# A change to a kernel

A Trainium2 kernel in Tile for eight cores. Each change is traced through the code before it is run; then its result is given, and at the end why.

## The inputs

From the reference program:

~~~python
D_MODEL = 1024
BATCH = 1
SEQ = 1024
DEPTH = 1
HEAD_DIM = 64
NSA_HEADS = 8
NSA_KV_HEADS = 2
NSA_GROUP = NSA_HEADS // NSA_KV_HEADS
CMP_BLOCK = 32
CMP_STRIDE = 16
CMP_HIDDEN = 256
SLC_BLOCK = 64
N_SELECT = 16
WINDOW = 512
NSA_Q_BLOCK = 64
N_BRANCH = 3
CONV_CHANNELS = 256
CONV_WIDTH = 31
GLA_HEADS = 4
GLA_KEY_DIM = 128
GLA_VALUE_DIM = 256
GLA_GATE_RANK = 16
GLA_TAU = 16.0
GLA_CHUNK = 64
REL_BUCKETS = 32
REL_MAX_DIST = 128
D_FF = -(-8 * D_MODEL // (3 * 256)) * 256
PLE_DIM = 256
EPS = 1e-6
NEG = -1e30
BIG = 1e30
D_MIX = NSA_HEADS * HEAD_DIM + CONV_CHANNELS + GLA_VALUE_DIM
IN_SPLITS = (
    NSA_HEADS * HEAD_DIM,
    NSA_KV_HEADS * HEAD_DIM, NSA_KV_HEADS * HEAD_DIM,
    NSA_KV_HEADS * HEAD_DIM, NSA_KV_HEADS * HEAD_DIM,
    NSA_KV_HEADS * HEAD_DIM, NSA_KV_HEADS * HEAD_DIM,
    NSA_HEADS * N_BRANCH,
    2 * CONV_CHANNELS,
    GLA_KEY_DIM, GLA_KEY_DIM, GLA_VALUE_DIM,
    GLA_GATE_RANK,
    GLA_VALUE_DIM,
)
D_IN = sum(IN_SPLITS)
~~~

## The kernel

This version passes the check below. Parts that the changes do not touch are left out, as marked.

~~~python
import math
import numpy as np
import ml_dtypes
import concourse.bass as bass
import concourse.tile as tile
from concourse import mybir
BF = mybir.dt.bfloat16
F32 = mybir.dt.float32
ACT = mybir.ActivationFunctionType
OP = mybir.AluOpType
AX = mybir.AxisListType
ALL8 = ("core_a", "core_b", "hbm")
GROUPS = [list(range(8))]
EPS = 1e-6
NEG = -1e30
# ... lines 16 to 33 left out
def _consts():
    bf = ml_dtypes.bfloat16
    i = np.arange(128)
    ident = (i[:, None] == i[None, :]).astype(np.float32)
    j128 = (i[:, None] + i[None, :] == 127).astype(np.float32)
    j63 = (i[:, None] + i[None, :] == 62).astype(np.float32)
    wk = np.where(i[None, :] >= i[:, None], NEG, 0.0)
# ... lines 41 to 43 left out
    cb = np.concatenate([ident, j128, j63, wk, wq, tri], axis=1).astype(bf)
    lo = (same & (i[:, None] > i[None, :])).astype(np.float32)
    cf = np.concatenate([tri / 16.0, lo / 16.0], axis=1).astype(np.float32)
    d = np.arange(2048) - 1023
    b = _bucket(d)
    oh = np.zeros((33, 2048), np.float32)
# ... lines 50 to 58 left out
def kernel(tc, ins, outs):
    nc = tc.nc
    V, S, P, T, Y = nc.vector, nc.scalar, nc.gpsimd, nc.tensor, nc.sync
    cb_np, cf_np, oh_np, ind_np = _consts()
    cb_d = nc.inline_tensor(cb_np, name="c_bf")
    cf_d = nc.inline_tensor(cf_np, name="c_f32")
    oh_d = nc.inline_tensor(oh_np, name="c_oh")
    ind_d = nc.inline_tensor(ind_np, name="c_ind")
    w3 = ins["w_in"][0].rearrange("(k p) c -> p k c", p=128)
    out = outs[0]
    vtab = nc.dram_tensor("vtab", [2048], BF)
    es = ExitStack()
    es.enter_context(tc.manual_schedule())
    main = es.enter_context(tc.tile_pool(name="main", bufs=1))
    wk = es.enter_context(tc.tile_pool(name="wk", bufs=2))
    wts = es.enter_context(tc.tile_pool(name="wts", bufs=1))
    psn = [tc.tile_pool(name="psA", bufs=8, space=bass.MemoryType.PSUM)]
    psp = [psn[0].__enter__()]
    def next_psum(name, last=False):
        psn[0].__exit__(None, None, None)
        psn[0] = tc.tile_pool(name=name, bufs=8, space=bass.MemoryType.PSUM, reuse_waits="tile")
        psp[0] = es.enter_context(psn[0]) if last else psn[0].__enter__()
# ... lines 81 to 91 stand in the diff
        t = wts.tile(shape, BF, tag="w", bufs=NW, name=name)
        Y.dma_start(out=t[:], in_=src)
        return t
    def colsrc(nm, c0, n):
        return ins[nm][0].rearrange("(k p) c -> p k c", p=128)[:, :, c0:c0 + n]
# ... lines 97 to 103 stand in the diff
            mm(pw[:], zw[:, 0:128], zw[:], True, True, True)
    xown = main.tile([128, 1024], BF, name="xown")
    Y.dma_start(out=xown[:], in_=ins["x"][0])
    vecA = main.tile([128, 128], BF, name="vecA")
    V.memset(vecA[:], 0.0)
    S.dma_start(out=vecA[0:8, :], in_=ins["mix_norm_g"][0].rearrange("(a b) -> a b", b=128))
    cb = main.tile([128, 768], BF, name="cb")
# ... lines 111 to 127 stand in the diff
    V.memset(rel[:], 1.0)
# ... lines 129 to 142 stand in the diff
        V.tensor_scalar(t[:], sumsq, scale, EPS, OP.mult, OP.add)
        r = wk.tile([128, w], F32, tag="rr%d" % w, bufs=4, name="rr")
        P.tensor_tensor(r[:], t[:], mhalf[:, 0:w], OP.pow)
        return r
    KV = at_.tile([128, 2, 8, 128], BF, name="KV")
    QK = at_.tile([128, 3, 8, 128], BF, name="QK")
    Vsw = at_.tile([128, 8, 134], BF, name="Vsw")
    HR = at_.tile([64, 8, 64], BF, name="HR")
    GA = at_.tile([128, 8, 65], F32, name="GA")
# ... lines 152 to 163 stand in the diff
        shared_outs=[KV[:], QK[0:64], Vsw[:], HR[:], GA[:], HH[:, 1:9], RN[:]])
    col = col_cm.__enter__()
    sems = list(col.sems)
    def xch(k, o, i, acquire, **kw):
        inc = col.remote_dma_broadcast_einops(o, i, remote_sem=sems[k], **kw)
        col.wait_inc(sems[k], inc, acquire=[acquire])
# ... lines 170 to 176 stand in the diff
    P.dma_start(out=vecs[32:64, 64:128], in_=ins["cmp_pos_v"][0])
    P.dma_start(out=vecs[0:1, 0:32], in_=ins["cmp_b1_k"][0:1, :])
    P.dma_start(out=vecs[0:1, 32:64], in_=ins["cmp_b1_v"][0:1, :])
# ... lines 180 to 189 stand in the diff
        for k in range(8):
            o = pa_[:, k * 128:(k + 1) * 128] if k < 5 else pb_[:, (k - 5) * 128:(k - 4) * 128]
            T.transpose(o, h[:, k * 128:(k + 1) * 128], ident)
        o = wk.tile([128, 8, 128], BF, tag="hT", bufs=2, name=name)
        V.tensor_tensor(o[:, 0:5, :], pa_[:, 0:640].rearrange("p (a b) -> p a b", a=5),
                        gcols[:, 0:5].unsqueeze(2).to_broadcast([128, 5, 128]), OP.mult)
        for k in range(5, 8):
            S.activation(o[:, k, :], pb_[:, (k - 5) * 128:(k - 4) * 128], ACT.Copy, scale=gcols[:, k:k + 1])
        return o
    warm(13)
    pt = sbank(BF, name="pt_vecA")
    T.transpose(pt[:, 0:128], vecA[:], ident)
# ... lines 202 to 211 stand in the diff
    DG = [wts.tile([128, 31, 128], BF, tag="w", bufs=NW, name="DG%d" % c) for c in range(2)]
    cols = main.tile([128, 128], F32, name="cols")
    posT = main.tile([128, 32], BF, name="posT")
    def build_dg(a, b, eng):
        for t in range(a, b):
            c = cols[:, 64 + (t % 31) * 2 + t // 31:65 + (t % 31) * 2 + t // 31]
            if eng is S:
                S.activation(DG[t // 31][:, t % 31, :], ident, ACT.Copy, scale=c)
            else:
                eng.tensor_scalar(DG[t // 31][:, t % 31, :], ident, c, None, OP.mult)
    skv = at_.tile([128, 2, 128], BF, name="skv")
    sv = at_.tile([128, 8, 134], BF, name="sv")
# ... lines 224 to 302 stand in the diff
            dst, src = sqk[:, 4 * t + o:4 * t + o + 3:2, 0, :], p3[o * 64:o * 64 + 64]
            if t == 0:
                V.tensor_scalar(dst, src, 0.125, None, OP.mult)
# ... lines 306 to 332 stand in the diff
    pown = main.tile([128, 256], BF, name="pown")
    wpp = [None]
    def ldp():
        wpp[0] = wload(ins["ple_w_proj"][0].rearrange("(k p) c -> p k c", p=128), [128, 2, 1024], "wpp")
    fg, fu, fd, wpg = [None] * 6, [None] * 6, [None] * 6, [None] * 2
    def ldg(c, ld=wload):
        n = 512 if c < 5 else 256
        fg[c] = ld(colsrc("ffn_w_gate", c * 512, n), [128, 8, n], "fg%d" % c)
    def ldu(c, ld=wload):
        n = 512 if c < 5 else 256
        fu[c] = ld(colsrc("ffn_w_up", c * 512, n), [128, 8, n], "fu%d" % c)
# ... lines 344 to 384 stand in the diff
    gkt = at_.tile([128, 128], F32, name="gkt")
    eb = at_.tile([128, 128], F32, name="eb")
    enb = at_.tile([128, 128], F32, name="enb")
# ... lines 388 to 392 left out
    def gla1b():
        pfm = bank(name="pfm")
        proj(pfm[:, 0:128], C3, 0)
        proj(pfm[:, 128:256], C3, 128)
        S.copy(gqk[:], pfm[:, 0:256])
    def gla1c():
        ptk = bank(name="ptk")
        for k in range(8):
            mm(ptk[:, 0:384], xT[:, k, :], C3[:, k, 128:512], k == 0, k == 7)
# ... lines 402 to 405 left out
    def gla1d():
# ... lines 407 to 415 left out
    def gla1e():
        pU = bank(name="pU")
        mm(pU[:], kd[:], gvz[:].rearrange("p a b -> p (a b)"), True, True)
        for h in range(4):
            r = slice(h * 32, h * 32 + 32)
            S.copy(U01[r, :, :], pU[:].rearrange("p (c f) -> p c f", c=2)[r, :, h * 64:h * 64 + 64])
        P.tensor_scalar(sg_[:, 0:64], U0, eb[:, 127:128], None, OP.mult)
        P.tensor_tensor(sg_[:, 0:64], sg_[:, 0:64], U01[:, 1, :], OP.add)
        P.tensor_tensor(sg_[:, 64:65], eb[:, 63:64], eb[:, 127:128], OP.mult)
        xch(4, GA[:], sg_[:], GA[:], repeat="R p f -> S p R f")
        P.tensor_scalar(qt[:], gqk[:, 0:128], 32.0 ** -0.5, None, OP.mult)
        P.tensor_tensor(qt[:], qt[:], eb[:], OP.mult)
        P.tensor_tensor(kt[:], gqk[:, 128:256], enb[:], OP.mult)
        for h in range(4):
            P.tensor_copy(qtz[h * 32:h * 32 + 32, h, :], qt[h * 32:h * 32 + 32, :])
    grg = main.tile([128, 256], F32, name="grg")
    def gla_gate():
        pgr = bank(name="pgr")
        for k in range(8):
            mm(pgr[:, 0:256], xT[:, k, :], C4[:, k, 16:272], k == 0, k == 7)
        e = wk.tile([128, 256], F32, tag="ge", name="ge")
# ... lines 437 to 443 stand in the diff
    def gla_scan():
        P.memset(Sx[:, 0, :], 0.0)
        for n in range(7):
            P.tensor_scalar(Sx[:, n + 1, :], Sx[:, n, :], GA[:, n, 64:65], None, OP.mult)
            P.tensor_tensor(Sx[:, n + 1, :], Sx[:, n + 1, :], GA[:, n, 0:64], OP.add)
        S0 = at_.tile([128, 2, 64], F32, name="S0")
        P.tensor_copy(S0[:, 0, :], Sx[:, bass.ds(pidp, 1), :].rearrange("p o f -> p (o f)"))
        P.tensor_scalar(S0[:, 1, :], S0[:, 0, :], eb[:, 63:64], None, OP.mult)
        P.tensor_tensor(S0[:, 1, :], S0[:, 1, :], U0, OP.add)
        for h in range(4):
            r = slice(h * 32, h * 32 + 32)
            P.tensor_copy(Sz[r, :, h * 64:h * 64 + 64], S0[r, :, :])
    aT = at_.tile([128, 4, 128], BF, name="aT")
    def gla2a():
        pa = bank(name="pa")
        mm(pa[:], kt[:], qtz[:].rearrange("p a b -> p (a b)"), True, True)
        V.tensor_tensor(aT[:], pa[:].rearrange("p (a b) -> p a b", a=4), TRI.unsqueeze(1).to_broadcast([128, 4, 128]), OP.mult)
    def gla2b():
        po = bank(name="pogla")
# ... lines 463 to 472 left out
    def gla2c():
# ... lines 474 to 480 left out
    def conv1():
        pc = bank(name="pconv")
# ... lines 483 to 485 left out
        S.activation(e[:], pc[:, 256:512], ACT.Tanh, scale=0.5)
        V.scalar_tensor_tensor(hT[:, :, 32:160], e[:].rearrange("p (a b) -> p a b", a=2), 1.0,
                               pc[:, 0:256].rearrange("p (a b) -> p a b", a=2), OP.add, OP.mult)
        xch(5, HH[:, 1:9], hT[:, :, 128:160], HH[:, 1:9], repeat="R p h t -> S p R h t")
        gate_on(hT[0:1, 1, 128:160])
# ... lines 491 to 496 left out
    def halo():
        P.tensor_copy(hT[:, :, 0:32], HH[:, bass.ds(pidp, 1), :, :].rearrange("p o h t -> p (o h) t"))
    cy = main.tile([128, 256], F32, name="cy")
    def conv2(h2):
        pcv = bank(name="pcv")
# ... lines 502 to 508 stand in the diff
        ldg(2)
        bst = main.tile([128, 6], F32, name="bst")
        V.bn_stats(bst[:], cy[:])
        mv = main.tile([128, 2], F32, name="mv")
        V.bn_aggr(mv[:], bst[:])
        cr = rstd_of(mv[:, 1:2], 1, 1.0)
        G["cv"] = (cy, mv, cr)
# ... lines 516 to 523 stand in the diff
        e2 = wk.tile([128, 256], F32, tag="ge", name="ge2")
        S.activation(e2[:], cy[:], ACT.Tanh)
        P.tensor_scalar(e2[:], e2[:], 1.0, None, OP.add)
        P.tensor_tensor(ycv, e2[:], cy[:], OP.mult)
    gate = Vsw[:, :, 130:133]
    sn = main.tile([128, 8, 64], BF, name="sn")
    Q = [QK[:, b, :, :].rearrange("p a b -> p (a b)") for b in range(3)]
    qa, KA = Q[0], (None, Q[1], Q[2])
    def cmp_kv():
        pk = bank(name="pkc")
        for r in range(8):
            mm(pk[0:64, 0:63], W2[:, r, 0, :], HR[:, r, 0:63], r == 0, r == 7)
        for r in range(8):
            mm(pk[0:63, 64:128], HR[:, r, 0:63], W2[:, r, 1, :], r == 0, r == 7)
        V.tensor_copy(kca[0:64, 0:63], pk[0:64, 0:63])
        S.copy(Vc[0:63, 0:64], pk[0:63, 64:128])
    def cmp_max():
        pc = bank(name="pc1")
        for i in range(8):
# ... lines 543 to 591 stand in the diff
            add = None
            if br == 0:
                add = (J63, HC[:, i * 128:(i + 1) * 128])
                mm(o, kca[:], qi, True, False, True)
            else:
                if j == i:
                    add = (J128, HT[:, 0:128])
                elif j == i - 1:
                    add = (J128, HT[:, 128:256])
                elif br == 2 and j == i - 4:
                    add = (ident, WK)
                mm(o, KA[br][:, j * 128:(j + 1) * 128], qi, True, add is None, True)
# ... lines 604 to 618 stand in the diff
        V.tensor_scalar(dn[:], pair[:, :, :, 64:65].rearrange("p a b c -> p a (b c)"), 1e-30, None, OP.max)
        V.reciprocal(dn[:], dn[:])
        V.tensor_tensor(dn[:], dn[:], gate[:, i0:i0 + 2, :], OP.mult)
        t0 = at_.tile([128, 2, 3, 64], F32, tag="t0", bufs=2, name="t0")
        V.tensor_tensor(t0[:], pair[:, :, :, 0:64], dn[:].unsqueeze(3).to_broadcast([128, 2, 3, 64]), OP.mult)
        t1 = at_.tile([128, 2, 64], F32, tag="t1", bufs=2, name="t1")
        E = V if i0 == 0 else P
        E.tensor_tensor(t1[:], t0[:, :, 0, :], t0[:, :, 1, :], OP.add)
        E.tensor_tensor(sn[:, i0:i0 + 2, :], t1[:], t0[:, :, 2, :], OP.add)
    def ple_proj():
        ptp = sbank(BF, n=1024, name="ptp")
        for k in range(2):
            T.transpose(ptp[:, k * 128:(k + 1) * 128], pown[:, k * 128:(k + 1) * 128], ident)
        pT_ = wk.tile([128, 256], BF, tag="pT_", bufs=1, name="pT_")
        V.tensor_copy(pT_[:], ptp[:, 0:256])
        for c in range(2):
            pb2 = sbank(name="ppp")
            for k in range(2):
                mm(pb2[:], pT_[:, k * 128:(k + 1) * 128], wpp[0][:, k, c * 512:(c + 1) * 512], k == 0, k == 1)
# ... lines 638 to 698 stand in the diff
    late = es.enter_context(tc.tile_pool(name="late", bufs=1, reuse_waits="tile"))
    def lload(src, shape, name):
        t = late.tile(shape, BF, tag="l", bufs=NL, name=name)
        Y.dma_start(out=t[:], in_=src)
        return t
    gate_on(RN[0:1, 7, :])
# ... lines 705 to 712 left out
    ldg(5)
    ldu(5)
    ldd(5)
# ... lines 716 to 722 stand in the diff
    V.tensor_copy(yT[:, 4:8, :], ptz[:, 0:512].rearrange("p (a b) -> p a b", a=4))
    ple_proj()
    px = [sbank(name="px%d" % c) for c in range(2)]
    for c in range(2):
        for k in range(4, 8):
            mm(px[c][:], yT[:, k, :], wo[c][:, k, :], k == 4, False)
    warm(4)
    pty = sbank(BF, n=1024, name="pty2")
    RNf = RN[:].rearrange("p a b -> p (a b)")
    for k in range(4):
        T.transpose(pty[:, k * 128:(k + 1) * 128], RNf[:, k * 128:(k + 1) * 128], ident)
    V.tensor_copy(yT[:, 0:4, :], pty[:, 0:512].rearrange("p (a b) -> p a b", a=4))
    x1 = wk.tile([128, 1024], F32, tag="xf", bufs=3, name="x1")
    junk2 = wk.tile([128, 1024], BF, tag="junk", bufs=1, name="junk2")
    def sumsq(x, c, ss):
        sl = slice(c * 512, c * 512 + 512)
# ... lines 739 to 747 left out
    for c in range(2):
        sl = slice(c * 512, c * 512 + 512)
# ... lines 750 to 785 left out
    x2 = wk.tile([128, 1024], F32, tag="xf", bufs=3, name="x2")
    x2b = wk.tile([128, 1024], BF, tag="hn", bufs=2, name="x2b")
    for c in range(2):
        sl = slice(c * 512, c * 512 + 512)
        V.tensor_tensor(x2[:, sl], pd[c][:], x1[:, sl], OP.add)
        S.copy(x2b[:, sl], x2[:, sl])
    warm(6)
    x2T = transp(x2b, cols[:, 16:24], "x2T")
# ... lines 794 to 796 left out
    r2h = main.tile([128, 1], F32, name="r2h")
    V.tensor_scalar(r2h[:], r2[:], 0.5, None, OP.mult)
    pgt = [sbank(name="pgt%d" % c) for c in range(2)]
    th = wk.tile([128, 1024], F32, tag="xf", bufs=3, name="th")
    x3 = wk.tile([128, 1024], F32, tag="xf", bufs=3, name="x3")
    x3g = main.tile([128, 1024], F32, name="x3g")
    for c in range(2):
        sl = slice(c * 512, c * 512 + 512)
        for k in range(8):
            mm(pgt[c][:], x2T[:, k, :], wpg[c][:, k, :], k == 0, k == 7)
        S.activation(th[:, sl], pgt[c][:], ACT.Tanh, scale=r2h[:])
# ... lines 808 to 814 stand in the diff
    for c in range(2):
        sl = slice(c * 512, c * 512 + 512)
        if c == 0:
            V.tensor_scalar(fin[:, sl], x3g[:, sl], r3[:], None, OP.mult)
        else:
            S.activation(fin[:, sl], x3g[:, sl], ACT.Copy, scale=r3[:])
        inc = col.remote_dma_broadcast_einops(evr[c][:], fin[:, sl], remote_sem=sems[c], repeat="R p f -> S p R f")
        col.wait_inc(sems[c], inc, acquire=[evr[c][:]])
    for c in range(2):
        Y.dma_start(out=ov[:, :, c * 512:c * 512 + 512], in_=evr[c][:])
    es.close()
~~~

## The check

Each version is built for the chip and then run in the instruction-level simulator with its race detector on. The run must end, and the outputs must be finite and agree with the reference within bounds. A version can fail by a data race, a semaphore race, a deadlock, NaN or inf, wrong values, a read of memory that it has not written, or a refusal by the build. The simulator fills memory that was never written with NaN and refuses most reads of bytes that still belong to an earlier tile. Tile gives a tile its slot at its first write; tiles of one tag take their slots in the order in which the code first writes them, while other ready work may be reordered; a deadlock over slots is found when the kernel is built. The race detector takes semaphore waits and drains, with what follows from them, as order. Queue order serves between TensorE's matmuls and transposes, except in the row-tile case below; on another engine it does not order a compute instruction's write after an earlier compute instruction's read, whatever the distance. It also counts as data races, when nothing orders them, two engines on one PSUM bank and 32-partition quadrant, reads included; two matmuls from different row tiles of one tiling mode into one bank and quadrant; and two Pool instructions in which different Q7 cores both read or both write the same 16 partitions, the cores being counted from each operand's start partition. A wait on an engine's compute instruction covers its earlier compute instructions. Most reads of SBUF or PSUM bytes last written under another tensor's name are refused, padding included.

## Change 1, to the kernel above

~~~diff
--- before.py
+++ after.py
@@ -81,11 +81,12 @@
     at_cm = tc.tile_pool(name="attn", bufs=1)
     at_ = at_cm.__enter__()
     def bank(dt=F32, n=512, name=None, tag="bk"):
-        return psp[0].tile([128, n], dt, tag=tag, bufs=2 if tag == "p2" else 1, name=name or "pst")
+        return psp[0].tile([128, n], dt, tag=tag, bufs=2, name=name or "pst")
     def sbank(dt=F32, n=512, name=None):
         return psp[0].tile([128, n], dt, tag="b", bufs=8, name=name or "pst")
     def big(name):
-        return psp[0].tile([128, 1024], F32, tag="bb", bufs=2, name=name)
+        return psp[0].tile([128, 1024], F32, tag="bb", bufs=nbig[0], name=name)
+    nbig = [3]
     def mm(o, l, r, st, sp, skip=False):
         T.matmul(o, l, r, start=st, stop=sp, skip_group_check=skip)
     def wload(src, shape, name):
@@ -97,7 +98,6 @@
     zw = main.tile([128, 512], BF, name="zw")
     V.memset(zw[:], 0.0)
     ow = main.tile([128, 512], BF, name="ow")
-    V.memset(ow[:], 1.0)
     def warm(n):
         pw = sbank(name="pw")
         for _ in range(n):
@@ -111,17 +111,16 @@
     Y.dma_start(out=cb[:], in_=cb_d[:, :])
     ident, J128, J63 = cb[:, 0:128], cb[:, 128:256], cb[:, 256:384]
     WK, WQ, TRI = cb[:, 384:512], cb[:, 512:640], cb[:, 640:768]
-    ident = cb[:, 0:128]
     def bcast(eng, nm, n, src):
         t = main.tile([128, n], BF, name="bc_" + nm)
         eng.dma_start(out=t[:], in_=src.to_broadcast([128, n]))
         return t
     sqk = wts.tile([64, 8, 3, 128], BF, tag="w", bufs=NW, name="sqk")
-    C0 = wload(w3[:, :, 512:896], [128, 8, 384], "C0")
-    C1 = wload(w3[:, :, 896:1304], [128, 8, 408], "C1")
-    C2 = wload(w3[:, :, 0:512], [128, 8, 512], "C2")
+    CB = wload(w3[:, :, 768:1152], [128, 8, 384], "CB")
+    CQ = wload(w3[:, :, 0:512], [128, 8, 512], "CQ")
+    CV = wload(w3[:, :, 512:768], [128, 8, 256], "CV")
+    CW = wload(w3[:, :, 1152:1304], [128, 8, 152], "CW")
     wga = main.tile([128, 8, 16], BF, name="wga")
-    S.dma_start(out=wga[:], in_=w3[:, :, 2328:2344])
     vecs = main.tile([128, 128], BF, name="vecs")
     V.memset(vecs[:], 0.0)
     rel = main.tile([33, 1], BF, name="rel")
@@ -129,14 +128,15 @@
     P.dma_start(out=rel[0:32, :], in_=ins["rel_bias"][:, :])
     oh = wk.tile([33, 2048], BF, tag="xf", bufs=3, name="oh")
     P.dma_start(out=oh[:], in_=oh_d[:, :])
-    P.dma_start(out=vecs[64:126, :], in_=ins["conv_w"][0].rearrange("l (h c) -> (l h) c", h=2))
-    scr = nc.dram_tensor("scr", [8, 64], BF)
+    S.dma_start(out=vecs[64:126, :], in_=ins["conv_w"][0].rearrange("l (h c) -> (l h) c", h=2))
+    scr = nc.dram_tensor("scr", [16, 64], BF)
     gates_n = [0]
     def gate_on(ap):
         Y.dma_start(out=scr[gates_n[0]:gates_n[0] + 1, 0:ap.shape[-1]], in_=ap)
         gates_n[0] += 1
     mhalf = main.tile([128, 8], F32, name="mhalf")
     V.memset(mhalf[:], -0.5)
+    V.memset(ow[:], 1.0)
     pidp = P.partition_id()
     def rstd_of(sumsq, n, scale, w=1):
         t = wk.tile([128, w], F32, tag="rs%d" % w, bufs=4, name="rs")
@@ -152,12 +152,26 @@
     HH = at_.tile([128, 9, 2, 32], BF, name="HH")
     RN = main.tile([128, 8, 64], BF, name="RN")
     Z = at_.tile([128, 8, 128], BF, name="Z")
-    Zc = at_.tile([128, 3, 128], BF, name="Zc")
+    Zc = at_.tile([128, 8, 128], BF, name="Zc")
     Vc = at_.tile([128, 65], BF, name="Vc")
     gvz = at_.tile([128, 2, 256], BF, name="gvz")
     qtz = at_.tile([128, 4, 128], BF, name="qtz")
     Sz = at_.tile([128, 2, 256], BF, name="Sz")
     kca = at_.tile([128, 128], BF, name="kca")
+    HC = at_.tile([128, 1024], BF, name="HC")
+    HT = at_.tile([128, 256], BF, name="HT")
+    def flat2(t):
+        s = t.shape
+        if len(s) == 3:
+            t = t.rearrange("p a b -> p (a b)")
+        return t.rearrange("p (a b) -> p a b", b=512)
+    def fillv(dst, src, eng=None):
+        d = flat2(dst)
+        src = src.unsqueeze(1).to_broadcast([dst.shape[0], d.shape[1], 512])
+        if eng is S:
+            S.activation(d, src, ACT.Copy)
+        else:
+            V.tensor_copy(d, src)
     V.memset(HH[:, 0, :, :], 0.0)
     col_cm = tc.collective(
         replica_groups=GROUPS, sems=7,
@@ -170,7 +184,10 @@
     hn = wk.tile([128, 1024], BF, tag="hn", bufs=2, name="hn")
     junk = wk.tile([128, 1024], BF, tag="junk", bufs=1, name="junk")
     ss = wk.tile([128, 1], F32, tag="ss", bufs=4, name="ss")
+    fillv(QK[64:128, 0], zw[64:128, :], S)
+    fillv(QK[64:128, 1], zw[64:128, :], S)
     S.activation(junk[:], xown[:], ACT.Square, accum_out=ss[:])
+    S.dma_start(out=wga[:], in_=w3[:, :, 2328:2344])
     r0 = rstd_of(ss[:], 1, 1.0 / 1024)
     V.tensor_scalar(hn[:], xown[:], r0[:], None, OP.mult)
     P.dma_start(out=vecs[32:64, 0:64], in_=ins["cmp_pos_k"][0])
@@ -180,10 +197,8 @@
     P.dma_start(out=vecs[8:16, :], in_=ins["ffn_norm_g"][0].rearrange("(a b) -> a b", b=128))
     P.dma_start(out=vecs[16:24, :], in_=ins["ple_norm_g"][0].rearrange("(a b) -> a b", b=128))
     WB = at_.tile([128, 32, 64], BF, name="WB")
-    V.memset(WB[0:64, :, 32:64], 0.0)
-    V.memset(WB[64:128, :, 0:32], 0.0)
-    P.dma_start(out=WB[0:64, :, 0:32], in_=ins["cmp_w1_k"][0].rearrange("(l d) h -> d l h", d=64))
-    P.dma_start(out=WB[64:128, :, 32:64], in_=ins["cmp_w1_v"][0].rearrange("(l d) h -> d l h", d=64))
+    fillv(QK[64:128, 2], zw[64:128, :])
+    fillv(HC[:], zw[:])
     def transp(h, gcols, name):
         pa_ = sbank(BF, n=1024, name="pta_" + name)
         pb_ = sbank(BF, n=1024, name="ptb_" + name)
@@ -202,10 +217,19 @@
     colA = main.tile([128, 8], F32, name="colA")
     V.tensor_copy(colA[:], pt[:, 0:8])
     xT = transp(hn, colA[:], "xT")
-    warm(2)
-    V.tensor_copy(kca[:], zw[:, 0:128])
-    V.memset(kca[96:97, 0:63], 1.0)
-    V.tensor_copy(Zc[:].rearrange("p a b -> p (a b)"), zw[:, 0:384])
+    vrow = wk.tile([1, 2048], BF, tag="xf", bufs=3, name="vrow")
+    pvb = [sbank(name="pv%d" % c) for c in range(4)]
+    for c in range(4):
+        mm(pvb[c][0:1, :], rel[:], oh[:, c * 512:c * 512 + 512], True, True)
+    for c in range(4):
+        if c % 2 == 0:
+            S.copy(vrow[:, c * 512:(c + 1) * 512], pvb[c][0:1, :])
+        else:
+            V.tensor_copy(vrow[:, c * 512:(c + 1) * 512], pvb[c][0:1, :])
+    vt = vtab[:]
+    S.dma_start(out=vtab[:].rearrange("(a b) -> a b", a=1), in_=vrow[:])
+    Y.dma_start(out=HT[:], in_=bass.AP(tensor=vt.tensor, offset=896, ap=[[1, 128], [1, 256]]))
+    Y.dma_start(out=HC[0:63, :], in_=bass.AP(tensor=vt.tensor, offset=0, ap=[[16, 63], [1, 1024]]))
     C3 = wts.tile([128, 8, 512], BF, tag="w", bufs=NW, name="C3")
     C4 = wts.tile([128, 8, 272], BF, tag="w", bufs=NW, name="C4")
     C5 = wts.tile([128, 8, 512], BF, tag="w", bufs=NW, name="C5")
@@ -224,79 +248,15 @@
     def proj(o, w, c0):
         for k in range(8):
             mm(o, w[:, k, c0:c0 + o.shape[0]], xT[:, k, :], k == 0, k == 7)
-    pk = [sbank(name="pkv%d" % t) for t in range(2)]
-    for t in range(2):
-        proj(pk[t][:, 0:128], C0, t * 128)
-    V.tensor_copy(skv[0:64, 0, :], pk[0][0:64, 0:128])
-    S.copy(skv[64:128, 0, :], pk[1][0:64, 0:128])
-    V.tensor_copy(skv[0:64, 1, :], pk[0][64:128, 0:128])
-    S.copy(skv[64:128, 1, :], pk[1][64:128, 0:128])
-    xch(0, KV[:], skv[:], KV[:], repeat="R p g t -> S p g R t")
-    warm(4)
-    vrow = wk.tile([1, 2048], BF, tag="xf", bufs=3, name="vrow")
-    for c in range(4):
-        pv = sbank(name="pv")
-        mm(pv[0:1, :], rel[:], oh[:, c * 512:c * 512 + 512], True, True)
-        if c % 2 == 0:
-            S.copy(vrow[:, c * 512:(c + 1) * 512], pv[0:1, :])
-        else:
-            V.tensor_copy(vrow[:, c * 512:(c + 1) * 512], pv[0:1, :])
-    S.dma_start(out=vtab[:].rearrange("(a b) -> a b", a=1), in_=vrow[:])
-    HT = at_.tile([128, 256], BF, name="HT")
-    HC = at_.tile([128, 1024], BF, name="HC")
-    vt = vtab[:]
-    V.tensor_copy(HC[:].rearrange("p (a b) -> p a b", a=2), zw[:].unsqueeze(1).to_broadcast([128, 2, 512]))
-    Y.dma_start(out=HT[:], in_=bass.AP(tensor=vt.tensor, offset=896, ap=[[1, 128], [1, 256]]))
-    Y.dma_start(out=HC[0:63, :], in_=bass.AP(tensor=vt.tensor, offset=0, ap=[[16, 63], [1, 1024]]))
-    cf = main.tile([128, 256], F32, name="cf")
-    P.dma_start(out=cf[:], in_=cf_d[:, :])
-    walpha = main.tile([16, 128], BF, name="walpha")
-    P.dma_start(out=walpha[:], in_=ins["gla_w_alpha"][0])
-    balpha = bcast(P, "balpha", 128, ins["gla_b_alpha"][0:1, :])
-    zb = zw[64:128, :].unsqueeze(1)
-    for b in range(3):
-        S.activation(QK[64:128, b, :, :].rearrange("p a b -> p (a b)").rearrange("p (a b) -> p a b", a=2),
-                     zb.to_broadcast([64, 2, 512]), ACT.Copy)
     pks, pkw = sbank(name="pks"), sbank(name="pkw")
-    proj(pks[:, 0:128], C0, 256)
-    proj(pkw[:, 0:128], C1, 128)
-    V.memset(sv[:, :, 64:65], 1.0)
-    V.memset(sv[:, :, 129:130], 1.0)
-    V.memset(sv[:, :, 133:134], 0.0)
+    proj(pks[:, 0:128], CB, 0)
+    proj(pkw[:, 0:128], CB, 256)
+    pq = [sbank(name="pq%d" % t) for t in range(2)]
+    for b in range(4):
+        proj(pq[b // 2][:, (b % 2) * 128:(b % 2) * 128 + 128], CQ, b * 128)
     for g in range(2):
         V.tensor_copy(sqk[:, g * 4:g * 4 + 4, 1, :], pks[g * 64:g * 64 + 64, 0:128].unsqueeze(1).to_broadcast([64, 4, 128]))
         S.copy(sqk[:, g * 4:g * 4 + 4, 2, :], pkw[g * 64:g * 64 + 64, 0:128].unsqueeze(1).to_broadcast([64, 4, 128]))
-    pvs, pvw = sbank(name="pvs"), sbank(name="pvw")
-    for k in range(8):
-        mm(pvs[:, 0:128], xT[:, k, :], C1[:, k, 0:128], k == 0, k == 7)
-    for k in range(8):
-        mm(pvw[:, 0:152], xT[:, k, :], C1[:, k, 256:408], k == 0, k == 7)
-    pga = sbank(name="pga")
-    gaT = main.tile([16, 128], BF, name="gaT")
-    proj(pga[0:16, 0:128], wga, 0)
-    eg = wk.tile([128, 24], F32, tag="eg", name="eg")
-    S.activation(eg[:], pvw[:, 128:152], ACT.Tanh, scale=0.5)
-    for g in range(2):
-        V.tensor_copy(sv[:, g * 4:g * 4 + 4, 0:64], pvs[:, g * 64:g * 64 + 64].unsqueeze(1).to_broadcast([128, 4, 64]))
-        S.copy(sv[:, g * 4:g * 4 + 4, 65:129], pvw[:, g * 64:g * 64 + 64].unsqueeze(1).to_broadcast([128, 4, 64]))
-    V.tensor_copy(gaT[:], pga[0:16, 0:128])
-    V.tensor_scalar(sv[:, :, 130:133], eg[:].rearrange("p (a b) -> p a b", a=8), 0.5, 0.5, OP.mult, OP.add)
-    pt = sbank(BF, name="pt_vec")
-    T.transpose(pt[:, 0:128], vecs[:], ident)
-    V.tensor_copy(cols[:], pt[:, 0:128])
-    V.tensor_copy(posT[:], cols[:, 32:64])
-    V.tensor_scalar(cols[:, 64:126], cols[:, 64:126], 0.5, None, OP.mult)
-    pla = sbank(name="pla")
-    mm(pla[:, 0:128], gaT[:], walpha[:], True, True)
-    xa = at_.tile([128, 128], F32, name="xa")
-    ab = at_.tile([128, 128], F32, name="ab")
-    la = at_.tile([128, 128], F32, name="la")
-    V.tensor_tensor(xa[:], pla[:, 0:128], balpha[:], OP.add)
-    V.scalar_tensor_tensor(ab[:], xa[:], -1.0, xa[:], OP.mult, OP.min)
-    build_dg(0, 8, V)
-    pq = [sbank(name="pq%d" % t) for t in range(2)]
-    for b in range(4):
-        proj(pq[b // 2][:, (b % 2) * 128:(b % 2) * 128 + 128], C2, b * 128)
     for t in range(2):
         p3 = pq[t][:, 0:256].rearrange("p (a b) -> p a b", a=2)
         for o in range(2):
@@ -306,27 +266,66 @@
             else:
                 S.activation(dst, src, ACT.Copy, scale=0.125)
     xch(1, QK[0:64], sqk[:], QK[0:64], rearrange="R p S b t -> S p b R t")
+    pk = [sbank(name="pkv%d" % t) for t in range(2)]
+    for t in range(2):
+        proj(pk[t][:, 0:128], CV, t * 128)
+    V.tensor_copy(skv[0:64, 0, :], pk[0][0:64, 0:128])
+    S.copy(skv[64:128, 0, :], pk[1][0:64, 0:128])
+    V.tensor_copy(skv[0:64, 1, :], pk[0][64:128, 0:128])
+    S.copy(skv[64:128, 1, :], pk[1][64:128, 0:128])
+    xch(0, KV[:], skv[:], KV[:], repeat="R p g t -> S p g R t")
+    gate_on(sqk[0:1, 7, 0, 0:64])
+    Y.dma_start(out=C3[:], in_=w3[:, :, 1816:2328])
+    P.dma_start(out=WB[0:64, :, 0:32], in_=ins["cmp_w1_k"][0].rearrange("(l d) h -> d l h", d=64))
+    P.dma_start(out=WB[64:128, :, 32:64], in_=ins["cmp_w1_v"][0].rearrange("(l d) h -> d l h", d=64))
+    pvs, pvw = sbank(name="pvs"), sbank(name="pvw")
+    for k in range(8):
+        mm(pvs[:, 0:128], xT[:, k, :], CB[:, k, 128:256], k == 0, k == 7)
+    for k in range(8):
+        mm(pvw[:, 0:152], xT[:, k, :], CW[:, k, 0:152], k == 0, k == 7)
+    pga = sbank(name="pga")
+    gaT = main.tile([16, 128], BF, name="gaT")
+    proj(pga[0:16, 0:128], wga, 0)
+    V.memset(sv[:, :, 64:65], 1.0)
+    V.memset(sv[:, :, 129:130], 1.0)
+    V.memset(sv[:, :, 133:134], 0.0)
+    eg = wk.tile([128, 24], F32, tag="eg", name="eg")
+    S.activation(eg[:], pvw[:, 128:152], ACT.Tanh, scale=0.5)
+    for g in range(2):
+        V.tensor_copy(sv[:, g * 4:g * 4 + 4, 0:64], pvs[:, g * 64:g * 64 + 64].unsqueeze(1).to_broadcast([128, 4, 64]))
+        S.copy(sv[:, g * 4:g * 4 + 4, 65:129], pvw[:, g * 64:g * 64 + 64].unsqueeze(1).to_broadcast([128, 4, 64]))
+    V.tensor_scalar(sv[:, :, 130:133], eg[:].rearrange("p (a b) -> p a b", a=8), 0.5, 0.5, OP.mult, OP.add)
     xch(2, Vsw[:], sv[:], Vsw[:], rearrange="R p S f -> S p R f")
-    S.activation(ab[:], ab[:], ACT.Exp)
-    S.activation(ab[:], ab[:], ACT.Ln, bias=1.0)
-    V.scalar_tensor_tensor(la[:], xa[:], 0.0, ab[:], OP.min, OP.subtract)
-    def fill(dst, src):
-        V.tensor_copy(dst.rearrange("p a b -> p (a b)").rearrange("p (a b) -> p a b", a=2),
-                      src.unsqueeze(1).to_broadcast([dst.shape[0], 2, 512]))
-    fill(QK[64:65, 1, :, :], ow[64:65, :])
-    fill(QK[64:66, 2, :, :], ow[64:66, :])
-    fill(QK[64:65, 2, :, :], zw[64:65, :])
-    V.tensor_copy(Z[:].rearrange("p a b -> p (a b)").rearrange("p (a b) -> p a b", a=2), zw[:].unsqueeze(1).to_broadcast([128, 2, 512]))
+    pt = sbank(BF, name="pt_vec")
+    T.transpose(pt[:, 0:128], vecs[:], ident)
+    warm(8)
+    V.tensor_copy(cols[:], pt[:, 0:128])
+    V.tensor_scalar(cols[:, 64:126], cols[:, 64:126], 0.5, None, OP.mult)
+    fillv(Z[:], zw[:])
+    fillv(QK[64:65, 1], ow[64:65, :])
+    fillv(QK[64:66, 2], ow[64:66, :])
+    fillv(QK[64:65, 2], zw[64:65, :])
+    V.tensor_copy(posT[:], cols[:, 32:64])
+    V.tensor_copy(gaT[:], pga[0:16, 0:128])
+    for h_ in range(2):
+        V.tensor_copy(WB[h_ * 64:h_ * 64 + 64, :, 32 - h_ * 32:64 - h_ * 32], zw[h_ * 64:h_ * 64 + 64, 0:32].unsqueeze(1).to_broadcast([64, 32, 32]))
+    fillv(Zc[:], zw[:])
+    V.tensor_copy(kca[:], zw[:, 0:128])
+    V.memset(kca[96:97, 0:63], 1.0)
     V.memset(Vc[:], 0.0)
     V.memset(Vc[0:63, 64:65], 1.0)
+    cf = main.tile([128, 256], F32, name="cf")
+    P.dma_start(out=cf[:], in_=cf_d[:, :])
+    walpha = main.tile([16, 128], BF, name="walpha")
+    P.dma_start(out=walpha[:], in_=ins["gla_w_alpha"][0])
+    balpha = bcast(P, "balpha", 128, ins["gla_b_alpha"][0:1, :])
     W2 = at_.tile([64, 8, 2, 64], BF, name="W2")
-    V.memset(W2[0:32, :, 1, :], 0.0)
-    V.memset(W2[32:64, :, 0, :], 0.0)
     P.dma_start(out=W2[0:32, :, 0, :], in_=ins["cmp_w2_k"][0].rearrange("(r j) d -> j r d", j=32))
     P.dma_start(out=W2[32:64, :, 1, :], in_=ins["cmp_w2_v"][0].rearrange("(r j) d -> j r d", j=32))
-    gate_on(sqk[0:1, 7, 0, 0:64])
-    Y.dma_start(out=C3[:], in_=w3[:, :, 1816:2328])
-    Y.dma_start(out=C4[:], in_=w3[:, :, 2328:2600])
+    for h_ in range(2):
+        V.tensor_copy(W2[h_ * 32:h_ * 32 + 32, :, 1 - h_, :], zw[h_ * 32:h_ * 32 + 32, :].rearrange("p (a b) -> p a b", a=8))
+    for t in (gvz, qtz, Sz):
+        S.activation(t[:].rearrange("p a b -> p (a b)"), zw[:], ACT.Copy)
     wo = [None, None]
     def ldo(c):
         wo[c] = wload(colsrc("w_out", c * 512, 512), [128, 8, 512], "wout%d" % c)
@@ -344,41 +343,52 @@
     def ldd(c, ld=wload):
         n = 4 if c < 5 else 2
         fd[c] = ld(ins["ffn_w_down"][0].rearrange("(k p) c -> p k c", p=128)[:, c * 4:c * 4 + n, :], [128, n, 1024], "fd%d" % c)
-    pb = sbank(name="pbias")
-    for l in range(32):
-        mm(pb[0:64, 0:1], WB[:, l, :], posT[:, l:l + 1], l == 0, l == 31)
+    Y.dma_start(out=C4[:], in_=w3[:, :, 2328:2600])
+    Y.dma_start(out=C5[:], in_=w3[:, :, 1304:1816])
+    next_psum("psB")
+    xa = at_.tile([128, 128], F32, name="xa")
+    ab = at_.tile([128, 128], F32, name="ab")
+    la = at_.tile([128, 128], F32, name="la")
+    def decay():
+        pla = bank(name="pla")
+        mm(pla[:, 0:128], gaT[:], walpha[:], True, True)
+        V.tensor_tensor(xa[:], pla[:, 0:128], balpha[:], OP.add)
+        V.scalar_tensor_tensor(ab[:], xa[:], -1.0, xa[:], OP.mult, OP.min)
+        S.activation(ab[:], ab[:], ACT.Exp)
+        S.activation(ab[:], ab[:], ACT.Ln, bias=1.0)
+        V.scalar_tensor_tensor(la[:], xa[:], 0.0, ab[:], OP.min, OP.subtract)
     hb = main.tile([64, 1], F32, name="hb")
-    V.tensor_tensor(hb[:], pb[0:64, 0:1], cols[0:64, 0:1], OP.add)
     shd = at_.tile([64, 8, 64], BF, name="shd")
     V.memset(shd[:, :, 63:64], 0.0)
     KVf = KV[:].rearrange("p g a b -> p g (a b)")
-    ph = sbank(name="phid")
-    phv = ph[0:64, 0:126].rearrange("p (g n) -> p g n", g=2)
-    for l in range(32):
-        mm(phv, WB[:, l, :], KVf[:, :, l:l + 993:16], l == 0, l == 31)
-    hx = wk.tile([64, 2, 63], F32, tag="hx", name="hx")
-    V.tensor_scalar(hx[:], phv, hb[:], 0.5, OP.add, OP.mult)
-    he = wk.tile([64, 2, 63], F32, tag="he", name="he")
-    S.activation(he[:], hx[:], ACT.Tanh)
-    for g in range(2):
-        V.scalar_tensor_tensor(shd[:, g * 4:g * 4 + 4, 0:63], he[:, g, :].unsqueeze(1).to_broadcast([64, 4, 63]), 1.0,
-                               hx[:, g, :].unsqueeze(1).to_broadcast([64, 4, 63]), OP.add, OP.mult)
-    xch(3, HR[:], shd[:], HR[:], rearrange="R p S f -> S p R f")
-    build_dg(31, 46, S)
-    build_dg(16, 31, P)
-    glag = bcast(P, "glag", 256, ins["gla_norm_g"][0:1, :])
-    lng = bcast(P, "lng", 256, ins["conv_ln_g"][0:1, :])
-    lnb = bcast(P, "lnb", 256, ins["conv_ln_b"][0:1, :])
-    cvb = bcast(P, "cvb", 256, ins["conv_b"][0:1, :])
-    P.dma_start(out=pown[:], in_=ins["p"][0, 0])
-    fing = bcast(P, "fing", 1024, ins["final_norm_g"].rearrange("(a b) -> a b", a=1))
-    gate_on(shd[0:1, 7, :])
-    Y.dma_start(out=C5[:], in_=w3[:, :, 1304:1816])
-    ldo(0)
-    ldo(1)
-    for t in (gvz, qtz, Sz):
-        S.activation(t[:].rearrange("p a b -> p (a b)"), zw[:], ACT.Copy)
-    next_psum("psB")
+    def hidden1():
+        pb = bank(name="pbias")
+        for l in range(32):
+            mm(pb[0:64, 0:1], WB[:, l, :], posT[:, l:l + 1], l == 0, l == 31)
+        V.tensor_tensor(hb[:], pb[0:64, 0:1], cols[0:64, 0:1], OP.add)
+    def hidden2():
+        ph = bank(name="phid")
+        phv = ph[0:64, 0:126].rearrange("p (g n) -> p g n", g=2)
+        for l in range(32):
+            mm(phv, WB[:, l, :], KVf[:, :, l:l + 993:16], l == 0, l == 31)
+        hx = wk.tile([64, 2, 63], F32, tag="hx", name="hx")
+        V.tensor_scalar(hx[:], phv, hb[:], 0.5, OP.add, OP.mult)
+        he = wk.tile([64, 2, 63], F32, tag="he", name="he")
+        S.activation(he[:], hx[:], ACT.Tanh)
+        for g in range(2):
+            V.scalar_tensor_tensor(shd[:, g * 4:g * 4 + 4, 0:63], he[:, g, :].unsqueeze(1).to_broadcast([64, 4, 63]), 1.0,
+                                   hx[:, g, :].unsqueeze(1).to_broadcast([64, 4, 63]), OP.add, OP.mult)
+        xch(3, HR[:], shd[:], HR[:], rearrange="R p S f -> S p R f")
+        gate_on(shd[0:1, 7, :])
+        ldo(0)
+        ldo(1)
+    def consts():
+        G["glag"] = bcast(P, "glag", 256, ins["gla_norm_g"][0:1, :])
+        G["lng"] = bcast(P, "lng", 256, ins["conv_ln_g"][0:1, :])
+        G["lnb"] = bcast(P, "lnb", 256, ins["conv_ln_b"][0:1, :])
+        G["cvb"] = bcast(P, "cvb", 256, ins["conv_b"][0:1, :])
+        P.dma_start(out=pown[:], in_=ins["p"][0, 0])
+        G["fing"] = bcast(P, "fing", 1024, ins["final_norm_g"].rearrange("(a b) -> a b", a=1))
     G = {}
     gqk = at_.tile([128, 256], F32, name="gqk")
     gv = at_.tile([128, 256], BF, name="gv")
@@ -437,7 +447,7 @@
         S.activation(e[:], pgr[:, 0:256], ACT.Tanh, scale=0.5)
         V.scalar_tensor_tensor(e[:], e[:], 1.0, pgr[:, 0:256], OP.add, OP.mult)
         P.tensor_scalar(e[:], e[:], 0.5, None, OP.mult)
-        P.tensor_tensor(grg[:], e[:], glag[:], OP.mult)
+        P.tensor_tensor(grg[:], e[:], G["glag"][:], OP.mult)
     ysm = main.tile([128, 512], BF, name="ysm")
     ycv, ygl = ysm[:, 0:256], ysm[:, 256:512]
     Sx = at_.tile([128, 8, 64], F32, name="Sx")
@@ -502,7 +512,7 @@
         sl = slice(h2 * 128, h2 * 128 + 128)
         for l in range(31):
             mm(pcv[:, 0:128], hT[:, h2, 2 + l:130 + l], DG[h2][:, l, :], l == 0, l == 30)
-        V.tensor_tensor(cy[:, sl], pcv[:, 0:128], cvb[:, sl], OP.add)
+        V.tensor_tensor(cy[:, sl], pcv[:, 0:128], G["cvb"][:, sl], OP.add)
         if h2 == 0:
             return
         ldd(1)
@@ -516,8 +526,8 @@
     def conv3():
         cy, mv, cr = G["cv"]
         P.tensor_scalar(cy[:], cy[:], mv[:, 0:1], cr[:], OP.subtract, OP.mult)
-        P.tensor_tensor(cy[:], cy[:], lng[:], OP.mult)
-        P.tensor_tensor(cy[:], cy[:], lnb[:], OP.add)
+        P.tensor_tensor(cy[:], cy[:], G["lng"][:], OP.mult)
+        P.tensor_tensor(cy[:], cy[:], G["lnb"][:], OP.add)
         P.tensor_scalar(cy[:], cy[:], 0.5, None, OP.mult)
     def conv4():
         cy, mv, cr = G["cv"]
@@ -543,49 +553,77 @@
             o = pc[:, i * 64:i * 64 + 63]
             mm(o, qa[:, i * 128:(i + 1) * 128], kca[:, 0:63], True, False, True)
             mm(o, HC[:, i * 128:(i + 1) * 128], J63[:, 0:63], False, True, True)
-        pcv_ = pc[:].rearrange("p (a b) -> p a b", a=8)
-        V.tensor_reduce(Zc[:, :, 96:97], pcv_[:, 5:8, 0:63], AX.X, OP.max, negate=True)
-        V.tensor_reduce(Z[:, 0:5, 96:97], pcv_[:, 0:5, 0:63], AX.X, OP.max, negate=True)
-        V.tensor_scalar(Z[:, 0, 96:97], Z[:, 0, 96:97], 1e20, None, OP.min)
+        V.tensor_reduce(Zc[:, :, 96:97], pc[:].rearrange("p (a b) -> p a b", a=8)[:, :, 0:63], AX.X, OP.max, negate=True)
+        V.tensor_scalar(Zc[:, 0, 96:97], Zc[:, 0, 96:97], 1e20, None, OP.min)
     def cmp_row():
-        pz = bank(name="pzc")
-        for a in range(3):
-            mm(pz[:, a * 128:a * 128 + 128], Zc[:, a, :], ident, True, True, True)
-        V.tensor_copy(qa[96:97, 640:1024], pz[96:97, 0:384])
-    def pass1(i, br):
+        for a in range(2):
+            pz = bank(name="pzc")
+            for t in range(4):
+                mm(pz[:, t * 128:t * 128 + 128], Zc[:, a * 4 + t, :], ident, True, True, True)
+            if a == 0:
+                V.tensor_copy(qa[96:97, 0:512], pz[96:97, 0:512])
+            else:
+                S.copy(qa[96:97, 512:1024], pz[96:97, 0:512])
+    def pass1(i, brs):
         qi = qa[:, i * 128:(i + 1) * 128]
-        ka = KA[br]
-        j0 = 0 if br == 1 else max(0, i - 4)
-        n = (i + 1 - j0) * 128
         pq = big("pq")
-        for b0 in range(0, n, 512):
-            b1 = min(n, b0 + 512)
-            adds = []
-            for j in range(j0, i + 1):
-                o = (j - j0) * 128
-                if b0 <= o < b1:
-                    if j == i:
-                        adds.append((o, HT[:, 0:128], J128))
-                    elif j == i - 1:
-                        adds.append((o, HT[:, 128:256], J128))
-                    elif br == 2 and j == i - 4:
-                        adds.append((o, ident, WQ))
-            mm(pq[:, b0:b1], qi, ka[:, j0 * 128 + b0:j0 * 128 + b1], True, not adds, True)
-            for t, (o, l, r) in enumerate(adds):
-                mm(pq[:, o:o + 128], l, r, False, t == len(adds) - 1, True)
-        V.tensor_reduce(Z[:, i, 63 + br:64 + br], pq[:, 0:n], AX.X, OP.max, negate=True)
+        for base, br in zip((0, 512), brs):
+            ka = KA[br]
+            j0 = 0 if br == 1 else max(0, i - 4)
+            n = (i + 1 - j0) * 128
+            for b0 in range(0, n, 512):
+                b1 = min(n, b0 + 512)
+                adds = []
+                for j in range(j0, i + 1):
+                    o = (j - j0) * 128
+                    if b0 <= o < b1:
+                        if j == i:
+                            adds.append((o, HT[:, 0:128], J128))
+                        elif j == i - 1:
+                            adds.append((o, HT[:, 128:256], J128))
+                        elif br == 2 and j == i - 4:
+                            adds.append((o, ident, WQ))
+                mm(pq[:, base + b0:base + b1], qi, ka[:, j0 * 128 + b0:j0 * 128 + b1], True, not adds, True)
+                for t, (o, l, r) in enumerate(adds):
+                    mm(pq[:, base + o:base + o + 128], l, r, False, t == len(adds) - 1, True)
+        if len(brs) == 2:
+            V.tensor_reduce(Z[:, i, 64:66], pq[:].rearrange("p (a b) -> p a b", a=2)[:, :, 0:n], AX.X, OP.max, negate=True)
+        else:
+            V.tensor_reduce(Z[:, i, 63 + br:64 + br], pq[:, 0:n], AX.X, OP.max, negate=True)
+    def maxrow(i0):
+        pz = bank(name="pz")
+        for t in range(4):
+            mm(pz[:, t * 128:(t + 1) * 128], Z[:, i0 + t, :], ident, True, True, True)
+        V.tensor_copy(qa[64:66, i0 * 128:i0 * 128 + 512], pz[64:66, 0:512])
+    groups = [(i, (br,)) for i in (7, 6, 5, 4) for br in (1, 2)] + [(i, (1, 2)) for i in (3, 2, 1, 0)]
+    fills1 = {
+        0: [decay, lambda: build_dg(0, 8, S)],
+        1: [hidden1, lambda: build_dg(8, 14, S)],
+        2: [hidden2],
+        3: [gla1b],
+        4: [gla1c, consts],
+        5: [gla1d],
+        6: [gla_gate],
+        7: [conv1, gla1e],
+        8: [lambda: maxrow(4), lambda: build_dg(14, 31, S)],
+        9: [cmp_kv, lambda: build_dg(31, 62, P)],
+        10: [cmp_max],
+        11: [cmp_row, lambda: maxrow(0)],
+    }
+    for n, (i, brs) in enumerate(groups):
+        pass1(i, brs)
+        for f in fills1.get(n, []):
+            f()
+    next_psum("psC")
+    nbig[0] = 2
     opair = [None]
-    def maxrow(i):
-        pz = bank(name="pz")
-        mm(pz[:, 0:128], Z[:, i, :], ident, True, True)
-        hi = 66 if i > 4 else 97
-        V.tensor_copy(qa[64:hi, i * 128:(i + 1) * 128], pz[64:hi, 0:128])
-    def blocks(i):
-        bl = [(i, 1, j) for j in range(i + 1)] + [(i, 2, j) for j in range(max(0, i - 4), i + 1)]
-        return bl + [(i, 0, 0)] if i <= 4 else bl
-    def chunk(bl, ex, c):
-        part = bl[c * 4:c * 4 + 4]
-        pT = bank(name="pT", tag="p2")
+    blk = []
+    for i in range(7, -1, -1):
+        blk += [(i, 1, j) for j in range(i + 1)] + [(i, 2, j) for j in range(max(0, i - 4), i + 1)] + [(i, 0, 0)]
+    exs = {}
+    def chunk(c):
+        part = blk[c * 8:c * 8 + 8]
+        pT = big("pT")
         for t, (i, br, j) in enumerate(part):
             qi = qa[:, i * 128:(i + 1) * 128]
             o = pT[:, t * 128:(t + 1) * 128]
@@ -604,15 +642,20 @@
             if add:
                 mm(o, add[0], add[1], False, True, True)
         n = len(part) * 128
-        S.activation(ex[:, c * 512:c * 512 + n], pT[:, 0:n], ACT.Exp)
-    def pvc(bl, ex, ts):
-        for t in ts:
-            if t >= len(bl):
-                continue
-            i, br, j = bl[t]
+        ex = at_.tile([128, 1024], BF, tag="ex", bufs=3, name="ex")
+        S.activation(ex[:, 0:n], pT[:, 0:n], ACT.Exp)
+        exs[c] = ex
+    def pvc(c):
+        ex = exs[c]
+        for t, (i, br, j) in enumerate(blk[c * 8:c * 8 + 8]):
+            if i % 2 == 1 and br == 1 and j == 0:
+                opair[0] = bank(name="po", tag="po")
+                mm(opair[0][:, 0:390], ident, zw[:, 0:390], True, False, True)
             po = opair[0][:, (i % 2) * 195:(i % 2) * 195 + 195]
             rhs = Vc[:] if br == 0 else Vsw[:, j, (br - 1) * 65:br * 65]
             mm(po[:, br * 65:br * 65 + 65], ex[:, t * 128:(t + 1) * 128], rhs, False, br == 0, True)
+            if br == 0 and i % 2 == 0:
+                combine(i)
     def combine(i0):
         pair = opair[0][:, 0:390].rearrange("p (a b c) -> p a b c", a=2, b=3)
         dn = wk.tile([128, 2, 3], F32, tag="dn", name="dn")
@@ -638,61 +681,17 @@
             S.activation(pph[:, c * 512:(c + 1) * 512], pb2[:], ACT.Copy, scale=0.5)
     pph = main.tile([128, 1024], BF, name="pph")
     yT = main.tile([128, 8, 128], BF, name="yT")
-    def keep(n=1):
-        for _ in range(n):
-            mm(opair[0][:, 0:390], zw[:, 0:128], zw[:, 0:390], False, False, True)
-    def keep(n=1):
-        kp = bank(name="kp")
-        for _ in range(n):
-            mm(kp[:], zw[:, 0:128], zw[:], True, True, True)
-    fills = {
-        (7, 0): [gla1b, lambda: build_dg(8, 12, V)], (7, 1): [gla1c, lambda: build_dg(12, 16, V)], (7, 2): [gla1d, lambda: build_dg(46, 50, V)], (7, 3): [cmp_kv],
-        (6, 0): [cmp_max, gla1e], (6, 1): [cmp_row, conv1, lambda: build_dg(50, 54, V)], (6, 2): [lambda: build_dg(54, 62, V)],
-        (5, 0): [gla_gate], (5, 1): [gla2a], (5, 2): [halo, gla_scan],
-        (4, 0): [lambda: conv2(0)], (4, 1): [lambda: conv2(1)],
-        (3, 0): [conv3],
-        (2, 0): [conv4, gla2b], (1, 0): [gla2c],
+    fills2 = {
+        0: [halo], 1: [gla2a], 2: [gla_scan], 3: [lambda: conv2(0)], 5: [lambda: conv2(1)], 6: [gla2b], 7: [conv3], 8: [gla2c], 9: [conv4],
     }
-    def p1(n):
-        if 0 <= n < 16:
-            pass1(7 - n // 2, 1 + n % 2)
-    for n in range(4):
-        p1(n)
-        if n == 2:
-            maxrow(7)
-    maxrow(6)
-    cmpl = [(7, 0, 0), (6, 0, 0), (5, 0, 0)]
-    exc = at_.tile([128, 384], BF, name="exc")
-    for i in range(7, -1, -1):
-        bl = blocks(i)
-        ex = at_.tile([128, 13 * 128], BF, tag="ex", bufs=2, name="ex")
-        nch = (len(bl) + 3) // 4
-        if i == 5:
-            chunk(cmpl, exc, 0)
-            pvc(cmpl, exc, (0, 1))
-            combine(6)
-        for c in range(max(nch, 2)):
-            if c < nch:
-                chunk(bl, ex, c)
-            if c < 2:
-                p1((7 - i) * 2 + 4 + c)
-            for f in fills.get((i, c), []):
-                f()
-            keep(2)
-            if c == 0 and i % 2 == 1:
-                opair[0] = bank(name="po", tag="po")
-                mm(opair[0][:, 0:390], ident, zw[:, 0:390], True, False, True)
-            if 0 < c <= nch:
-                pvc(bl, ex, range(c * 4 - 4, c * 4))
-        keep(1)
-        if i > 1:
-            maxrow(i - 2)
-        if max(nch, 2) == nch:
-            pvc(bl, ex, range(nch * 4 - 4, len(bl)))
-        if i == 5:
-            pvc(cmpl, exc, (2,))
-        if i % 2 == 0 and i < 6:
-            combine(i)
+    nch = (len(blk) + 7) // 8
+    for c in range(nch + 1):
+        if c < nch:
+            chunk(c)
+        for f in fills2.get(c, []):
+            f()
+        if c > 0:
+            pvc(c - 1)
     xch(6, RN[:], sn[:], RN[:], rearrange="R p S f -> S p R f")
     col_cm.__exit__(None, None, None)
     at_cm.__exit__(None, None, None)
@@ -716,7 +715,7 @@
     for c in range(2):
         wpg[c] = wload(colsrc("ple_w_gate", c * 512, 512), [128, 8, 512], "wpg%d" % c)
     evr = [wts.tile([128, 8, 512], BF, tag="w", bufs=NW, name="evr%d" % c) for c in range(2)]
-    next_psum("psC", True)
+    next_psum("psD", True)
     ptz = sbank(BF, n=1024, name="ptz")
     for k in range(4):
         T.transpose(ptz[:, k * 128:(k + 1) * 128], ysm[:, k * 128:(k + 1) * 128], ident)
@@ -808,7 +807,7 @@
         V.scalar_tensor_tensor(th[:, sl], th[:, sl], 1.0, pph[:, sl], OP.add, OP.mult)
         V.tensor_tensor(x3[:, sl], th[:, sl], x2[:, sl], OP.add)
         sumsq(x3, c, ssx[:, 4:6])
-        V.tensor_tensor(x3g[:, sl], x3[:, sl], fing[:, sl], OP.mult)
+        V.tensor_tensor(x3g[:, sl], x3[:, sl], G["fing"][:, sl], OP.mult)
     r3 = rstd2(ssx[:, 4:6])
     fin = wk.tile([128, 1024], BF, tag="hn", bufs=2, name="fin")
     ov = out[0].rearrange("(r p) f -> p r f", r=8)
~~~

### Trace

1. Hunks in order.
- `bank` now has `bufs=2` for every tag; `big` uses `nbig[0]`, 3 then 2.
- `V.memset(ow...)` moves down; the duplicate `ident` goes.
- C0/C1/C2 become CB/CQ/CV/CW in tag "w".
- The `wga` DMA moves later on the S queue and the `conv_w` DMA moves from P to the S queue; `scr` has 16 rows.
- Zc grows to 8 blocks; HC and HT are allocated early; `fillv` fills QK rows 64-127, HC, Z and Zc.
- The relative-bias row (pvb, vrow, vtab) moves before the projections.
- Projections and exchanges run in the order 1, 0, 2; WB and W2 zeros come from `zw`.
- Decay, hidden and constant loads become functions run in psB between pass1 groups.
- cmp_max/cmp_row cover all eight tiles; pass1 pairs branches; maxrow takes four tiles.
- Pass 2 becomes psC with chunks of 8 blocks; the last pool is psD.

2. Are there enough PSUM banks? psB holds "bk" 2 and "bb" 3 x 2 = 6, which makes 8; no "po" is written there. psC holds "bk" 2, "po" 2 and "bb" 2 x 2 = 4, which makes 8; `nbig[0] = 2` is set right after `next_psum("psC")`, before any `big`. Both are full and legal.

3. Do weight columns still match? The splits put cmp k/v at 512-767, slc k at 768, slc v at 896, win k at 1024, win v at 1152, gates at 1280-1303. CB starts at 768: `proj(pks, CB, 0)` is slc k, `CB[:, k, 128:256]` slc v, `proj(pkw, CB, 256)` win k. CW's 152 columns are win v plus gates, and `eg` reads 128:152. CV and CQ match. Nothing is off.

4. psA tag "b", 8 slots: pw, pt_vecA, two xT tiles and pv0-3 are 1 to 8; pks reuses a slot whose accesses are already queued. No wait points forward.

5. Fills: who writes the bytes? `fillv(QK[64:128, b])` flattens [64,8,128] to [64,2,512]; b = 0 and 1 on S, 2 on V, all from `zw`, set at the top. `ow` is set after `mhalf`, before `fillv(QK[64:65, 1], ow...)`. Final rows: KA[1] row 64 is one; KA[2] row 64 zero, row 65 one. HC is zeroed in full, then rows 0-62 are loaded. WB: h_=0 zeroes [0:64, :, 32:64], h_=1 zeroes [64:128, :, 0:32], the complements of the two DMAs. W2: `zw[...]` as [32,8,64] fills slot 1-h_, also the complement. sv columns 0-63, 64, 65-128, 129, 130-132 and 133 are all covered before xch(2).

6. pass1 by hand. n=0: i=7, br=1, j0=0, n=1024; matmuls at 0:512 and 512:1024, one bank each, adds at j=6 and 7. n=1: br=2, j0=3, n=640; 0:512 and 512:640. n=8: i=3 with (1,2): both j0=0, n=512, bases 0 and 512; `tensor_reduce` takes [128,2,512] to `Z[:, 3, 64:66]`, two values per partition. n=11: i=0, n=128, reads only 0:128 of each bank, both written. Each `start=True` clears only its own bank, after finished groups, so the bit rule in the Trainium skill's PSUM page is kept.

7. Could rows written into qa spoil a later score? maxrow(4) at n=8 writes columns 512:1024 of rows 64-65, after pass1 for i=7..4. cmp_max at n=10 reads all qa rows, but kca rows 64-65 are zero and qa row 96 is still zero. cmp_row and maxrow(0) come at n=11 after pass1(0). In pass 2, KA row 96 is zero, so a 1e20 in qa adds zero. `min` at 1e20 still covers tile 0, the only tile with wholly masked compressed queries.

8. Zc: eight reduces from one [128,512] bank; cmp_row makes two pz of 4 x 128 columns; V and S each copy row 96 from its own bank. In `cmp_row`, V and S do not share a bank.

9. Order of fills1: cols and posT come before hidden1; gaT, walpha and balpha before decay (n=0); `la` exists before gla1d (n=5); consts (n=4) sets `G["glag"]` before gla_gate (n=6). `G = {}` runs before the loop. gla1d's body is left out.

10. build_dg covers 0-8, 8-14, 14-31 and 31-62: every tap. The 0.5 on `cols` precedes. DG1 is first written at n=9 on P, before halo on P. Could loads in conv1 (left out in part) take all of tag "w" and hold P? By then CB, CQ, CV, CW, sqk, C3, C4 and C5 have had their last readers; DG0, wout0 and wout1 stay. The old order held DG0, DG1, wout0 and wout1 at this point with the same later loads, and `ldd(1)`, `ldg(2)` sit just behind conv2's last matmul. NW is not printed, so this stays a risk and no finding.

11. Pass 2: 36 + 30 + 8 = 74 blocks, nch = 10; chunk 9 has two blocks, so n=256 is written and read. Chunk 0 is (7,1,0..7). pvc(0) at t=0 opens po with the zero matmul over 390 columns; later adds use start False. For i=6 the same po serves; at (6,0,0) combine(6) runs. For i=5 a second po slot opens. Last: pvc(9) ends at (0,0,0), combine(0), then xch(6). `ex` has 3 slots and only c and c-1 are live. pT(c) needs the exp of c-2, already issued.

12. fills2: halo 0, gla2a 1, gla_scan 2, conv2 at 3 and 5, gla2b 6, conv3 7, gla2c 8, conv4 9: each after its source, and all ten keys are reached. `keep` and its kp bank vanish with no other use.

13. Space: Zc +1280 bytes, ex 6656 to 6144, exc -768: net 0. Tag "w" slot size stays 8192 bytes.

14. Exchanges: xch(1) before xch(0) on every core, own semaphores, each send ahead of its wait. The WB DMA follows and waits for nothing later. No cycle appears.

15. Weighing: no certain fault is found. The riskiest new access is DG1's late first write in tag "w", ahead of halo on P; it rests on the unprinted NW, with eight freed tiles as support. Next is the paired reduce, closed by both banks being written over 0:n. The forecast is a pass, with a slot deadlock as the main alternative.

Verdict before the run: it passes the check (chance of passing: 77 in 100).

### Result

The version passed the check.

## Why change 1 passed

A near version read memory that it had not written, or went out of bounds:

~~~text
concourse.bass_interp.WorkerFailure: Worker process crashed during simulation: 1 (exit code 1), 2 (exit code 1)
Worker 1 raised RuntimeError: Attempt to read data for sbuf tensor HC_158 (id: 35) accessed memory that's partially uninitialized
(The other workers' errors are in this exception's `raised`, and on stderr.)
~~~

From that version to this one:

~~~diff
--- before.py
+++ after.py
@@ -173,4 +173,5 @@
         else:
             V.tensor_copy(d, src)
+    V.memset(HH[:, 0, :, :], 0.0)
     col_cm = tc.collective(
         replica_groups=GROUPS, sems=7,
@@ -198,4 +199,5 @@
     WB = at_.tile([128, 32, 64], BF, name="WB")
     fillv(QK[64:128, 2], zw[64:128, :])
+    fillv(HC[:], zw[:])
     def transp(h, gcols, name):
         pa_ = sbank(BF, n=1024, name="pta_" + name)
@@ -306,8 +308,6 @@
     V.tensor_copy(posT[:], cols[:, 32:64])
     V.tensor_copy(gaT[:], pga[0:16, 0:128])
-    fillv(WB[0:64, :, 32:64].rearrange("p a b -> p (a b)") if False else HC[64:128], zw[64:128, :])
     for h_ in range(2):
         V.tensor_copy(WB[h_ * 64:h_ * 64 + 64, :, 32 - h_ * 32:64 - h_ * 32], zw[h_ * 64:h_ * 64 + 64, 0:32].unsqueeze(1).to_broadcast([64, 32, 32]))
-    V.tensor_copy(HC[32:64, 0:1], zw[32:64, 0:1]) if False else None
     fillv(Zc[:], zw[:])
     V.tensor_copy(kca[:], zw[:, 0:128])
~~~

The place most easily broken is `HC`. Its only loaded rows come from `Y.dma_start(out=HC[0:63, :], ...)`, which leaves row 63 and rows 64-127 unwritten, yet `mm(o, HC[:, i * 128:(i + 1) * 128], J63[:, 0:63], False, True, True)` in `cmp_max` and the `add = (J63, HC[...])` case of `chunk` read all 128 partitions. This version writes `fillv(HC[:], zw[:])` before the load, so every row is zero first and rows 0-62 are then overwritten.

The near version lacked that line. It zeroed only `HC[64:128]`; its other `HC` write, `V.tensor_copy(HC[32:64, 0:1], ...) if False else None`, never executes. Row 63 therefore had no writer, which fits the message "sbuf tensor HC_158 ... accessed memory that's partially uninitialized". The message does not name the reading instruction; likely it is the `cmp_max` matmul, the first printed one to read the full height. The rule comes from the check and the message: most reads of unwritten bytes are refused, here even where `J63` multiplies that row by zero.

The near version also lacked `V.memset(HH[:, 0, :, :], 0.0)`. `halo` copies `HH[:, bass.ds(pidp, 1), :, :]`, slot 0 when the partition id is 0, while `xch(5, ...)` fills slots 1 to 8; no printed run reached that failure.

On a chip. No chip run of this version is shown, and a pass in the simulator leaves that open.

The trace in hindsight. Step 5 decided it: "HC is zeroed in full, then rows 0-62 are loaded" closes the place where the near version broke. HH slot 0 was never checked.

No step's conclusion is overturned, but step 12 miscounts: `fills2` has nine keys (0 to 3 and 5 to 9), not ten; all nine are reached, since `c` runs from 0 to 10. Step 8's "eight reduces" are one `V.tensor_reduce` that gives eight maxima per partition. Step 13 recounts correctly: +1280 - 512 - 768 is 0. Step 11's 36 + 30 + 8 = 74 blocks and ten chunks recount correctly, as do step 2's 2 + 6 and 2 + 2 + 4 banks.

Step 10 rested on the unprinted NW and on left-out lines of `conv1`; step 9 on the left-out `gla1d`. The pass settles the slot doubt over DG1 for this build.

To carry over. When a fill is moved, split or merged around a partial DMA load, list the rows each writer covers against the rows every matmul reads, rows multiplied by zero included.
